# A change to a kernel

A Trainium2 kernel in Tile for eight cores. Each change is traced through the code before it is run; then its result is given, and at the end why.

## The inputs

From the reference program:

~~~python
D_MODEL = 1024
BATCH = 1
SEQ = 512
DEPTH = 1
HEAD_DIM = 64
SB_HEADS = 8
SW_HEADS = 8
SW_KV_HEADS = 2
SW_GROUP = SW_HEADS // SW_KV_HEADS
WINDOW = 128
BLOCK = 128
D_FF = 4 * D_MODEL
PLE_DIM = 256
N_BUCKETS = 32
MAX_DISTANCE = 128
EPS = 1e-6
SB_W = SB_HEADS * HEAD_DIM
SW_QW = SW_HEADS * HEAD_DIM
SW_KVW = SW_KV_HEADS * HEAD_DIM
IN_COLS = 3 * SB_W + SW_QW + 2 * SW_KVW + 2 * D_MODEL
kernel_name = "stick_breaking_swa_sink_hybrid_block"
_first_inputs = setup_float32
_narrow_inputs = setup_float32
_drawn_inputs = setup_float32
def setup_float32(seed: int = 0) -> dict:
    key = jax.random.key(0)
    ks = jax.random.split(key, 20)
    f32 = jnp.float32
    def nrm(k, shape, fan_in):
        return jax.random.normal(k, shape, f32) * (fan_in ** -0.5)
    return {
        "x": jax.random.normal(ks[0], (BATCH, SEQ, D_MODEL), f32),
        "p": jax.random.normal(ks[1], (DEPTH, BATCH, SEQ, PLE_DIM), f32),
        "w_in": nrm(ks[2], (DEPTH, D_MODEL, IN_COLS), D_MODEL),
        "w_up_a": nrm(ks[3], (DEPTH, SB_W, D_MODEL), SB_W),
        "w_up_b": nrm(ks[4], (DEPTH, SW_QW, D_MODEL), SW_QW),
        "w_o": nrm(ks[5], (DEPTH, D_MODEL, D_MODEL), D_MODEL),
        "w_ff1": nrm(ks[6], (DEPTH, D_MODEL, D_FF), D_MODEL),
        "w_ff2": nrm(ks[7], (DEPTH, D_FF, D_MODEL), D_FF),
        "w_pe": nrm(ks[8], (DEPTH, PLE_DIM, D_MODEL), PLE_DIM),
        "w_pg": nrm(ks[9], (DEPTH, D_MODEL, D_MODEL), D_MODEL),
        "g_mix": 1.0 + 0.01 * jax.random.normal(ks[10], (DEPTH, D_MODEL), f32),
        "g_mlp": 1.0 + 0.01 * jax.random.normal(ks[11], (DEPTH, D_MODEL), f32),
        "g_pe": 1.0 + 0.01 * jax.random.normal(ks[12], (DEPTH, D_MODEL), f32),
        "g_final": 1.0 + 0.01 * jax.random.normal(ks[13], (D_MODEL,), f32),
        "sinks": 0.5 * jax.random.normal(ks[14], (DEPTH, SW_HEADS), f32),
        "rel_bias": 0.5 * jax.random.normal(ks[15], (N_BUCKETS, SW_HEADS), f32),
    }
def setup_float32(seed=0):
    import zlib
    import numpy as np
    out = dict(_first_inputs(seed))
    spreads = {}
    factors = {}
    for name, (base, spread) in spreads.items():
        noise = np.random.default_rng([zlib.crc32(name.encode()), seed]).standard_normal(out[name].shape)
        drawn = base * np.exp(spread * noise) if base else spread * noise
        out[name] = __import__('jax').numpy.asarray(drawn.astype(out[name].dtype))
    for name, factor in factors.items():
        out[name] = (out[name] * factor).astype(out[name].dtype)
    return out
def setup_float32(seed=0):
    out = dict(_narrow_inputs(seed))
    wider = {'g_mix': 12.0, 'g_mlp': 7.61, 'g_pe': 12.0, 'g_final': 6.2, 'sinks': 12.0}
    for name, times in wider.items():
        mean = out[name].mean()
        out[name] = (mean + times * (out[name] - mean)).astype(out[name].dtype)
    return out
def setup_float32(seed=0):
    import zlib
    import numpy as np
    out = dict(_drawn_inputs(seed))
    spreads = {}
    factors = {'g_pe': 3.916}
    for name, (base, spread) in spreads.items():
        noise = np.random.default_rng([zlib.crc32(name.encode()), seed]).standard_normal(out[name].shape)
        drawn = base * np.exp(spread * noise) if base else spread * noise
        out[name] = __import__('jax').numpy.asarray(drawn.astype(out[name].dtype))
    for name, factor in factors.items():
        out[name] = (out[name] * factor).astype(out[name].dtype)
    return out
def setup_inputs():
    return {k: jnp.asarray(v).astype(jnp.bfloat16) for k, v in setup_float32(0).items()}
~~~

## The kernel

This version passes the check below.

~~~python
import math
import numpy as np
import ml_dtypes
from concourse import mybir
import concourse.bass as bass
from concourse.replica_groups import get_cc_xor_peer_info
BF = mybir.dt.bfloat16
F32 = mybir.dt.float32
ACT = mybir.ActivationFunctionType
ALU = mybir.AluOpType
ALLC = ("core_a", "core_b", "hbm")
NEG = -1e30
EPS = 1e-6
def input_shard_spec():
    return {
        "p": (None, None, ALLC, None),
        "w_ff1": (None, None, ALLC),
        "w_ff2": (None, ALLC, None),
        "sinks": (None, ALLC),
        "rel_bias": (None, ALLC),
    }
def _bucket_table():
    d = np.arange(128)
    df = np.maximum(d, 1).astype(np.float32)
    large = 16 + (np.log(df / np.float32(16)) / np.float32(math.log(8.0)) * np.float32(16)).astype(np.int32)
    large = np.minimum(large, 31)
    return np.where(d < 16, d, large)
def _consts():
    b = _bucket_table()
    c = np.zeros((33, 384), np.float32)
    for u in range(384):
        d = 255 - u
        if 0 <= d < 128:
            c[b[d], u] = 1.0
        else:
            c[32, u] = NEG
    return c
def kernel(tc, ins, outs):
    nc = tc.nc
    G = [list(range(8))]
    cst = _consts()
    cst_d = nc.inline_tensor(cst.astype(ml_dtypes.bfloat16))
    x_in = ins["x"][0]
    w_in = ins["w_in"][0].rearrange("(k p) n -> p k n", p=128)
    with (
        tc.sbuf_pool(name="sb", bufs=1) as sb,
        tc.tile_pool(name="dr", bufs=1, space=bass.MemoryType.DRAM) as dr,
        tc.psum_pool(name="psA", bufs=1) as psp,
    ):
        def ps(shape, bank, dt=F32, nm="ps"):
            return psp.tile(shape, dt, name=nm, tag=f"bank{bank}")
        g_send = [sb.tile([128, 8, 64], BF, name=f"g_send{m}") for m in range(2)]
        g_recv = [sb.tile([128, 8, 64], BF, name=f"g_recv{m}") for m in range(2)]
        o_send = sb.tile([128, 8, 64], BF, name="o_send")
        o_recv = sb.tile([128, 8, 64], BF, name="o_recv")
        NAG = 4
        h_send = [sb.tile([128, 2, 64], BF, name=f"h_send{j}") for j in range(NAG)]
        h_recv = [sb.tile([128, 8, 2, 64], BF, name=f"h_recv{j}") for j in range(NAG)]
        RSP = ((0, 0, 4), (0, 4, 4), (1, 0, 4), (1, 4, 2), (1, 6, 2))
        r_send = [sb.tile([128, 8, n, 32], BF, name=f"r_send{j}") for j, (_, _, n) in enumerate(RSP)]
        r_recv = [sb.tile([128, 8, n, 32], BF, name=f"r_recv{j}") for j, (_, _, n) in enumerate(RSP)]
        f_recv = [sb.tile([128, 8, 256], BF, name=f"f_recv{j}") for j in range(4)]
        shared = [*g_recv, o_recv, *h_recv, *r_recv, *f_recv]
        with tc.collective(replica_groups=G, shared_outs=[t[:] for t in shared], sems=16) as cc:
            sem_g0, sem_g1, sem_o, *rest = cc.sems
            sem_h, sem_r, sem_f = rest[0:4], rest[4:9], rest[9:13]
            ms = tc.manual_schedule(engines={mybir.EngineType.PE, mybir.EngineType.Activation, mybir.EngineType.DVE, mybir.EngineType.SP, mybir.EngineType.Pool})
            ms.__enter__()
            junk = sb.tile([128, 512], BF, name="junk")
            nc.vector.memset(junk[:], 0.0)
            dmy = sb.tile([128, 1], F32, name="dmy")
            nc.vector.memset(dmy[:], 0.0)
            wp = ps([128, 512], 0, nm="wp")
            def warm(n, c=512):
                for _ in range(n):
                    nc.tensor.matmul(wp[:, 0:c], junk[:, 0:128], junk[:, 0:c], start=True, stop=True)
            xt = [sb.tile([128, 1024], BF, name=f"x{t}") for t in range(4)]
            cb = sb.tile([33, 384], BF, name="cb")
            gm8 = sb.tile([8, 128], BF, name="gm8")
            g16 = sb.tile([24, 128], BF, name="g16")
            rel4 = sb.tile([33, 1], BF, name="rel4")
            snk1 = sb.tile([1, 1], BF, name="snk1")
            wqk = sb.tile([128, 8, 256], BF, name="wqk")
            wv = sb.tile([128, 8, 128], BF, name="wv")
            wg = sb.tile([128, 8, 256], BF, name="wg")
            rb_ = ins["rel_bias"][:]
            nc.scalar.dma_start(out=gm8[:], in_=ins["g_mix"][0].rearrange("(k p) -> k p", p=128))
            nc.scalar.dma_start(out=cb[:], in_=cst_d[:])
            nc.scalar.activation(dmy[:], dmy[:], ACT.Softplus)
            def load_x(t):
                nc.sync.dma_start(out=xt[t][:], in_=x_in[t * 128:(t + 1) * 128, :])
            load_x(0)
            load_x(1)
            load_x(2)
            pid = nc.sync.partition_id()
            grp = pid // 4
            nc.sync.dma_start(out=wqk[:, :, 128:192], in_=w_in[:, :, bass.ds(pid * 64 + 512, 64)])
            nc.sync.dma_start(out=wqk[:, :, 192:256], in_=w_in[:, :, bass.ds(grp * 64 + 2048, 64)])
            load_x(3)
            nc.sync.dma_start(out=wqk[:, :, 0:64], in_=w_in[:, :, bass.ds(pid * 64, 64)])
            nc.sync.dma_start(out=wqk[:, :, 64:128], in_=w_in[:, :, bass.ds(pid * 64 + 1536, 64)])
            line = sb.tile([1, 384], BF, name="line")
            bias = sb.tile([128, 256], BF, name="bias")
            def affine(t, pat, cm, base, op, fill):
                nc.gpsimd.affine_select(out=t, in_=t, compare_op=op, fill=fill, base=base, pattern=pat, channel_multiplier=cm)
            identt = sb.tile([128, 128], BF, name="identt")
            nc.gpsimd.memset(identt[:], 0.0)
            affine(identt[:], [[-1, 128]], 1, 0, ALU.not_equal, 1.0)
            ident = identt[:]
            identf = sb.tile([128, 128], F32, name="identf")
            hm = sb.tile([128, 1], F32, name="hm")
            epsc = sb.tile([128, 1], F32, name="epsc")
            nc.gpsimd.memset(epsc[:], EPS)
            nc.gpsimd.memset(hm[:], -0.5)
            fold = sb.tile([128, 128], F32, name="fold")
            ones = sb.tile([128, 128], BF, name="ones")
            msk = sb.tile([128, 128], BF, name="msk")
            tri = sb.tile([128, 128], BF, name="tri")
            negs = sb.tile([128, 128], BF, name="negs")
            nc.gpsimd.dma_start(out=rel4[0:32], in_=rb_)
            nc.gpsimd.memset(rel4[32:33], 1.0)
            nc.gpsimd.memset(ones[:], 1.0)
            flip = sb.tile([128, 128], BF, name="flip")
            def pool_consts():
                nc.gpsimd.memset(msk[:], 0.0)
                affine(msk[:], [[1, 128]], -1, 0, ALU.is_gt, NEG)
                nc.gpsimd.memset(tri[:], -1.0)
                affine(tri[:], [[-1, 128]], 1, 0, ALU.is_ge, 0.0)
                nc.gpsimd.memset(negs[:], -1.0)
                nc.gpsimd.memset(flip[:], 0.0)
                affine(flip[:], [[1, 128]], 1, -127, ALU.not_equal, 1.0)
            def pool_late():
                nc.gpsimd.tensor_copy(identf[:], ident)
                nc.gpsimd.memset(fold[:], 0.0)
                for b in (0, 32, -32, 64, -64, 96, -96):
                    affine(fold[:], [[-1, 128]], 1, b, ALU.not_equal, 1.0)
            def rsqrt_col(dst, ss, n, tagn):
                mean = sb.tile([n, 1], F32, name="mean" + tagn)
                nc.vector.tensor_scalar(mean[:], ss, 1.0 / 1024, EPS, ALU.mult, ALU.add)
                nc.gpsimd.tensor_tensor(dst, mean[:], hm[0:n], ALU.pow)
            gv4 = sb.tile([128, 32], F32, name="gv4")
            hT = sb.tile([128, 8, 512], BF, name="hT")
            ss0 = sb.tile([128, 4], F32, name="ss0")
            r0 = sb.tile([128, 4], F32, name="r0")
            mean0 = sb.tile([128, 4], F32, name="mean0")
            sq0 = sb.tile([128, 1024], BF, name="sq0")
            qT = sb.tile([128, 512], BF, name="qT")
            kT = sb.tile([128, 512], BF, name="kT")
            dg0 = [sb.tile([128, 128], BF, name=f"dg0{t}") for t in range(4)]
            gvp0 = ps([128, 8], 1, BF, nm="gvp0")
            kp = ps([128, 512], 7, nm="kp")
            qp = ps([128, 384], 6, nm="qp")
            tps = [[ps([128, 4, 128], 2 + 2 * (t % 2) + hf, nm=f"tp{t}") for hf in range(2)] for t in range(4)]
            def cs(t, n=1):
                return slice(t * 128, (t + n) * 128)
            def square(t):
                nc.scalar.activation(sq0[:], xt[t][:], ACT.Square, accum_out=ss0[:, t:t + 1])
                nc.gpsimd.tensor_scalar(mean0[:, t:t + 1], ss0[:, t:t + 1], 1.0 / 1024, EPS, ALU.mult, ALU.add)
                nc.gpsimd.tensor_tensor(r0[:, t:t + 1], mean0[:, t:t + 1], hm[:], ALU.pow)
            def diag(t):
                nc.vector.tensor_scalar(dg0[t][:], ident, r0[:, t:t + 1], None, ALU.mult)
            def transp(t):
                for k in range(8):
                    nc.tensor.matmul(tps[t][k // 4][:, k % 4, :], xt[t][:, cs(k)], ident, start=True, stop=True, skip_group_check=True)
            def evac(t, hf):
                h4 = slice(hf * 4, hf * 4 + 4)
                nc.vector.tensor_tensor(hT[:, h4, cs(t)], tps[t][hf][:], gv4[:, h4].unsqueeze(2).to_broadcast([128, 4, 128]), ALU.mult)
            def evac_act(t, hf):
                for k in range(4):
                    kk = hf * 4 + k
                    nc.scalar.mul(hT[:, kk, cs(t)], tps[t][hf][:, k, :], gv4[:, kk:kk + 1])
            def proj(dst, w, t, o=None):
                o = t if o is None else o
                for k in range(8):
                    nc.tensor.matmul(dst[:, cs(o)], w[:, k], hT[:, k, cs(t)], start=(k == 0), stop=(k == 7), skip_group_check=True)
            for t in range(3):
                square(t)
            wq_, wk_ = wqk[:, :, 0:128], wqk[:, :, 128:256]
            rb = sb.tile([128, 512], BF, name="rb")
            hTs = sb.tile([128, 8, 512], BF, name="hTs")
            def scale_h(eng, k):
                eng.tensor_tensor(hTs[:, k], hT[:, k], rb[:], ALU.mult)
            warm(6)
            nc.tensor.transpose(gvp0[:, 0:8], gm8[:], ident[0:8, 0:8])
            nc.vector.tensor_copy(gv4[:, 0:8], gvp0[:, 0:8])
            transp(0)
            evac(0, 0)
            evac(0, 1)
            transp(1)
            lp = ps([1, 384], 1, nm="lp")
            nc.tensor.matmul(lp[:], rel4[:], cb[:], start=True, stop=True)
            evac(1, 0)
            nc.vector.tensor_copy(line[:], lp[:])
            l_ = line[:]
            nc.sync.dma_start(out=bias[:], in_=bass.AP(tensor=l_.tensor, offset=l_.offset, ap=[list(l_.ap[0]), [1, 128], [1, 256]]))
            nc.sync.dma_start(out=snk1[:], in_=ins["sinks"][:])
            nc.sync.dma_start(out=wg[:], in_=w_in[:, :, bass.ds(pid * 256 + 2304, 256)])
            nc.sync.dma_start(out=wv[:, :, 0:64], in_=w_in[:, :, bass.ds(pid * 64 + 1024, 64)])
            nc.sync.dma_start(out=wv[:, :, 64:128], in_=w_in[:, :, bass.ds(grp * 64 + 2176, 64)])
            nc.sync.dma_start(out=g16[0:8], in_=ins["g_mlp"][0].rearrange("(k p) -> k p", p=128))
            nc.sync.dma_start(out=g16[8:16], in_=ins["g_pe"][0].rearrange("(k p) -> k p", p=128))
            nc.sync.dma_start(out=g16[16:24], in_=ins["g_final"][:].rearrange("(k p) -> k p", p=128))
            wab = sb.tile([128, 8, 1024], BF, name="wab")
            for ab, nm_ in enumerate(("w_up_a", "w_up_b")):
                wu = ins[nm_][0]
                for i in range(4):
                    nc.sync.dma_start(out=wab[:, 4 * ab + i, :], in_=bass.AP(tensor=wu.tensor, offset=wu.offset + i * 16 * 1024, ap=[[64 * 1024, 8], [1024, 16], [1, 1024]]))
            xo = sb.tile([64, 1024], BF, name="xo")
            wo = sb.tile([128, 8, 1024], BF, name="wo")
            wo_d = ins["w_o"][0].rearrange("(k p) n -> p k n", p=128)
            nc.sync.dma_start(out=wo[:, 0:4:2], in_=wo_d[:, 0:4:2])
            nc.sync.dma_start(out=wo[:, 4:8:2], in_=wo_d[:, 4:8:2])
            nc.sync.dma_start(out=wo[:, 1], in_=wo_d[:, 1])
            pt = sb.tile([64, 256], BF, name="pt")
            wpe = sb.tile([128, 2, 1024], BF, name="wpe")
            evac(1, 1)
            transp(2)
            evac(2, 0)
            evac_act(2, 1)
            square(3)
            pool_consts()
            for t in range(3):
                diag(t)
            proj(kp, wk_, 0)
            proj(kp, wk_, 1)
            transp(3)
            evac(3, 0)
            evac(3, 1)
            diag(3)
            proj(kp, wk_, 2)
            rbp = ps([128, 384], 2, nm="rbp")
            rbp3 = ps([128, 128], 1, nm="rbp3")
            for t in range(3):
                nc.tensor.matmul(rbp[:, cs(t)], ones[:], dg0[t][:], start=True, stop=True, skip_group_check=True)
            nc.scalar.copy(rb[:, 0:384], rbp[:])
            proj(qp, wq_, 0)
            proj(kp, wk_, 3)
            nc.tensor.matmul(rbp3[:], ones[:], dg0[3][:], start=True, stop=True, skip_group_check=True)
            nc.scalar.copy(rb[:, 384:512], rbp3[:])
            proj(qp, wq_, 1)
            proj(qp, wq_, 2)
            q3p = ps([128, 128], 0, nm="q3p")
            proj(q3p, wq_, 3, 0)
            nc.vector.tensor_tensor(kT[:], kp[:], rb[:], ALU.mult)
            for k in range(6, 8):
                scale_h(nc.gpsimd, k)
            pool_late()
            scale_h(nc.vector, 0)
            nc.vector.scalar_tensor_tensor(qT[:, 0:384], qp[:], 0.125, rb[:, 0:384], ALU.mult, ALU.mult)
            nc.vector.scalar_tensor_tensor(qT[:, 384:512], q3p[:], 0.125, rb[:, 384:512], ALU.mult, ALU.mult)
            for k in range(1, 6):
                scale_h(nc.vector, k)
            vt = sb.tile([128, 4, 128], BF, name="vt")
            vp = ps([128, 4, 128], 0, nm="vp")
            def value(t):
                for k in range(8):
                    nc.tensor.matmul(vp[:, t, :], hTs[:, k, cs(t)], wv[:, k, :], start=(k == 0), stop=(k == 7), skip_group_check=True)
            z = [ps([128, 512 - 128 * s], 2 + s, nm=f"z{s}") for s in range(4)]
            sc = [ps([128, 2, 256], 6 + j, nm=f"sc{j}") for j in range(2)]
            def sc_v(n):
                return sc[n // 2][:, n % 2, 128 if n == 0 else 0:256]
            for s in range(4):
                nc.tensor.matmul(z[s][:], kT[0:64, cs(s)], qT[0:64, s * 128:512], start=True, stop=False, skip_group_check=True)
                lo = 128 if s == 0 else 0
                nc.tensor.matmul(sc_v(s), qT[64:128, cs(s)], kT[64:128, (s - 1) * 128 + lo:(s + 1) * 128], start=(s % 2 == 0), stop=False, skip_group_check=True)
            skp = ps([128, 1], 1, nm="skp")
            snk = sb.tile([128, 1], F32, name="snk")
            for s in range(4):
                nc.tensor.matmul(z[s][:, 0:128], ident, msk[:], start=False, stop=True, skip_group_check=True)
            for n in range(4):
                lo = 128 if n == 0 else 0
                nc.tensor.matmul(sc_v(n), flip[:], bias[:, lo:256], start=False, stop=True, skip_group_check=True)
            nc.tensor.matmul(skp[:], ones[0:1, :], snk1[:], start=True, stop=True)
            for t in range(2):
                value(t)
            spt = [sb.tile([128, 512 - 128 * s], BF, name=f"sp{s}") for s in range(4)]
            for s in range(4):
                nc.scalar.activation(spt[s][:], z[s][:], ACT.Softplus)
            mx = sb.tile([128, 4], F32, name="mx")
            nc.vector.reduce_max(mx[:, 0:1], sc[0][:, 0, 128:256], axis=mybir.AxisListType.X)
            nc.vector.reduce_max(mx[:, 1:2], sc[0][:, 1, :], axis=mybir.AxisListType.X)
            nc.vector.reduce_max(mx[:, 2:4], sc[1][:], axis=mybir.AxisListType.X)
            nc.vector.tensor_copy(snk[:], skp[:])
            nm = sb.tile([128, 4], F32, name="nm")
            nc.vector.tensor_scalar(nm[:], mx[:], snk[:, 0:1], -1.0, ALU.max, ALU.mult)
            gps = [ps([128, 512], 1 - m, nm=f"gp{m}") for m in range(2)]
            def gate(m, ks):
                for k in ks:
                    nc.tensor.matmul(gps[m][:], wg[:, k, cs(m)], hTs[:, k, :], start=(k == 0), stop=(k == 7))
            for s in range(3, -1, -1):
                for jb in range(3, s - 1, -1):
                    nc.tensor.matmul(z[s][:, (jb - s) * 128:], tri[:] if jb == s else negs[:], spt[jb][:], start=False, stop=True, skip_group_check=True)
            nc.vector.tensor_copy(vt[:, 0:2], vp[:, 0:2])
            for t in range(2, 4):
                value(t)
            gate(0, range(2))
            e = sb.tile([128, 4, 256], BF, name="e")
            den = sb.tile([128, 4], F32, name="den")
            es = sb.tile([128, 4], F32, name="es")
            rd = sb.tile([128, 4], F32, name="rd")
            pr = sb.tile([128, 4, 256], BF, name="pr")
            prT = sb.tile([128, 8, 128], BF, name="prT")
            at = [sb.tile([128, 512 - 128 * s], BF, name=f"at{s}") for s in range(4)]
            nc.scalar.activation(es[:], nm[:], ACT.Exp, bias=snk[:, 0:1])
            for n in range(4):
                lo = 128 if n == 0 else 0
                nc.scalar.activation(e[:, n, lo:256], sc_v(n), ACT.Exp, bias=nm[:, n:n + 1], accum_out=den[:, n:n + 1])
            for s in range(4):
                nc.scalar.activation(at[s][:], z[s][:], ACT.Exp)
            ptp = ps([128, 8, 128], 6, BF, nm="ptp")
            def sw_add(n):
                nc.vector.tensor_tensor(den[:, n:n + 1], den[:, n:n + 1], es[:, n:n + 1], ALU.add)
            def sw_rec(n):
                nc.vector.reciprocal(rd[:, n:n + 1], den[:, n:n + 1])
            def sw_mul(n):
                lo = 128 if n == 0 else 0
                nc.vector.tensor_scalar(pr[:, n, lo:256], e[:, n, lo:256], rd[:, n:n + 1], None, ALU.mult)
                for b in range(lo // 128, 2):
                    nc.tensor.transpose(ptp[:, 2 * n + b, :], pr[:, n, b * 128:(b + 1) * 128], ident)
            sw_add(0)
            sw_rec(0)
            sw_add(1)
            sw_mul(0)
            sw_rec(1)
            sw_add(2)
            sw_mul(1)
            sw_rec(2)
            sw_add(3)
            sw_mul(2)
            sw_rec(3)
            gate(0, range(2, 3))
            sw_mul(3)
            nc.vector.tensor_copy(vt[:, 2:4], vp[:, 2:4])
            g16p = ps([128, 24], 3, BF, nm="g16p")
            nc.tensor.transpose(g16p[:], g16[:], ident[0:24, 0:24])
            gate(0, range(3, 5))
            nc.vector.tensor_copy(prT[:, 1:8], ptp[:, 1:8])
            ob = ps([128, 512], 7, nm="ob")
            for n in range(4):
                if n > 0:
                    nc.tensor.matmul(ob[64:128, cs(n)], vt[:, n - 1, 64:128], prT[:, 2 * n, :], start=True, stop=False, skip_group_check=True)
                nc.tensor.matmul(ob[64:128, cs(n)], vt[:, n, 64:128], prT[:, 2 * n + 1, :], start=(n == 0), stop=True, skip_group_check=True)
            oa = ps([128, 512], 2, nm="oa")
            for s in range(4):
                nc.tensor.matmul(oa[0:64, s * 128:], vt[:, s, 0:64], at[s][:], start=(s == 0), stop=(s == 3), skip_group_check=True)
            nc.vector.tensor_copy(o_send[64:128].rearrange("p a b -> p (a b)"), ob[64:128, :])
            o_trig = nc.scalar.copy(o_send[0:64].rearrange("p a b -> p (a b)"), oa[0:64, :])
            nc.vector.tensor_copy(gv4[:, 8:32], g16p[:])
            gate(0, range(5, 8))
            g_trig0 = nc.scalar.activation(g_send[0][:].rearrange("p a b -> p (a b)"), gps[0][:], ACT.Tanh, scale=0.5)
            gate(1, range(8))
            def after(dma, trig):
                tc.add_manual_dep(dma.ins, trig.ins.name, mybir.DependencyInfo(mybir.DependencyClass.Sync, mybir.DependencyReason.DATA), reason="after the exchange")
            inc = cc.remote_dma_broadcast_einops(o_recv[:], o_send[:], remote_sem=sem_o, rearrange="R (j d) S f -> S (R d) j f", sizes={"d": 16})
            cc.wait_inc(sem_o, inc, acquire=[o_recv[:]])
            wf1 = sb.tile([128, 8, 512], BF, name="wf1")
            wf1_d = ins["w_ff1"][0].rearrange("(k p) n -> p k n", p=128)
            after(nc.sync.dma_start(out=wo[:, 3], in_=wo_d[:, 3]), o_trig)
            after(nc.sync.dma_start(out=xo[:], in_=x_in[bass.ds(pid * 64, 64), :]), o_trig)
            after(nc.sync.dma_start(out=pt[:], in_=ins["p"][0, 0]), o_trig)
            for m in range(2):
                if m == 1:
                    after(nc.sync.dma_start(out=wo[:, 5], in_=wo_d[:, 5]), g_trig0)
                    g_trig = nc.scalar.activation(g_send[m][:].rearrange("p a b -> p (a b)"), gps[m][:], ACT.Tanh, scale=0.5)
                inc = cc.remote_dma_broadcast_einops(g_recv[m][:], g_send[m][:], remote_sem=(sem_g0, sem_g1)[m], rearrange="R p S f -> S p R f")
                cc.wait_inc((sem_g0, sem_g1)[m], inc, acquire=[g_recv[m][:]])
            after(nc.sync.dma_start(out=wo[:, 7], in_=wo_d[:, 7]), g_trig)
            wpe_d = ins["w_pe"][0].rearrange("(k p) n -> p k n", p=128)
            after(nc.sync.dma_start(out=wpe[:, 0], in_=wpe_d[:, 0]), g_trig)
            after(nc.sync.dma_start(out=wf1[:, 0:2], in_=wf1_d[:, 0:2]), g_trig)
            yab = [[ps([128, 4, 64], (3, 4, 0, 2)[2 * par + ab], nm="yab") for ab in range(2)] for par in range(2)]
            xp = [ps([128, 128], b_, nm=f"xp{b_}") for b_ in (6, 1, 7, 5)]
            mg = sb.tile([128, 8, 64], BF, name="mg")
            t1 = sb.tile([128, 8, 64], BF, name="t1")
            t2 = sb.tile([128, 8, 64], BF, name="t2")
            def up(par):
                c = slice(par, 8, 2)
                for ab, t_ in enumerate((t1, t2)):
                    y = yab[par][ab]
                    for m in range(par, 8, 2):
                        for j in range(4):
                            nc.tensor.matmul(y[:, m // 2, :], wab[:, 4 * ab + j, cs(m)], o_recv[:, 4 * ab + j, :], start=(j == 0), stop=(j == 3), skip_group_check=True)
                    nc.vector.scalar_tensor_tensor(t_[:, c], g_recv[par][:, 4 * ab:4 * ab + 4], 1.0, y[:], ALU.add, ALU.mult)
                nc.vector.tensor_tensor(mg[:, c], t1[:, c], t2[:, c], ALU.add)
            def wo_mm(mm, ks):
                for k in ks:
                    last = nc.tensor.matmul(xp[mm // 2][:, (mm % 2) * 64:(mm % 2 + 1) * 64], wo[:, k, cs(mm)], mg[:, k, :], start=(k == 0 and mm % 2 == 0), stop=(k == 7), skip_group_check=True)
                return last
            up(0)
            up(1)
            xop = ps([128, 10, 64], 3, BF, nm="xop")
            for k in range(8):
                nc.tensor.transpose(xop[:, k, :], xo[:, cs(k)], ident[0:64, 0:64])
            for k in range(2):
                nc.tensor.transpose(xop[:, 8 + k, :], pt[:, cs(k)], ident[0:64, 0:64])
            def wf1_scale(k):
                nc.vector.tensor_scalar(wf1[:, k], wf1[:, k], gv4[:, 8 + k:9 + k], None, ALU.mult)
            xoT = sb.tile([128, 512], BF, name="xoT")
            pT = sb.tile([128, 2, 64], BF, name="pT")
            nc.scalar.copy(xoT[:], xop[:, 0:8].rearrange("p a b -> p (a b)"))
            nc.scalar.mul(pT[:], xop[:, 8:10], 0.5)
            x1 = sb.tile([128, 8, 64], F32, name="x1")
            x1f = x1[:].rearrange("p a b -> p (a b)")
            def x1_piece(hf):
                c = slice(hf * 128, hf * 128 + 128)
                nc.vector.scalar_tensor_tensor(x1f[:, c], xp[hf][:], 0.5, xoT[:, c], ALU.mult, ALU.add)
            def wo_even(hf):
                for k in (0, 2, 4, 6):
                    for mm in (2 * hf, 2 * hf + 1):
                        wo_mm(mm, (k,))
            for hf in range(3):
                wo_even(hf)
            for hf in range(NAG):
                if hf == 2:
                    wo_even(3)
                for mm in range(hf * 2, hf * 2 + 2):
                    b_mm = wo_mm(mm, (1, 3, 5))
                    if mm == 1:
                        after(nc.sync.dma_start(out=wf1[:, 2:4], in_=wf1_d[:, 2:4]), b_mm)
                    if mm == 3:
                        after(nc.sync.dma_start(out=wf1[:, 4:6], in_=wf1_d[:, 4:6]), b_mm)
                    b_mm = wo_mm(mm, (7,))
                c = slice(hf * 128, hf * 128 + 128)
                h_trig = nc.vector.scalar_tensor_tensor(h_send[hf][:].rearrange("p a b -> p (a b)"), xp[hf][:], 0.5, xoT[:, c], ALU.mult, ALU.add)
                inc = cc.remote_dma_broadcast_einops(h_recv[hf][:], h_send[hf][:], remote_sem=sem_h[hf], repeat="R p m f -> S p R m f")
                cc.wait_inc(sem_h[hf], inc, acquire=[h_recv[hf][:]])
                if hf == 1:
                    x1_piece(0)
            after(nc.sync.dma_start(out=wf1[:, 6:8], in_=wf1_d[:, 6:8]), h_trig)
            after(nc.sync.dma_start(out=wpe[:, 1], in_=wpe_d[:, 1]), h_trig)
            wf1_scale(0)
            x1_piece(3)
            x1_piece(2)
            wf1_scale(1)
            x1_piece(1)
            wf1_scale(2)
            wf1_scale(3)
            wf2 = sb.tile([128, 4, 1024], BF, name="wf2")
            after(nc.sync.dma_start(out=wf2[:], in_=ins["w_ff2"][0].rearrange("(k p) n -> p k n", p=128)), h_trig)
            wpg = sb.tile([128, 8, 1024], BF, name="wpg")
            wpg_d = ins["w_pg"][0].rearrange("(k p) n -> p k n", p=128)
            after(nc.sync.dma_start(out=wpg[:, 0:2], in_=wpg_d[:, 0:2]), h_trig)
            for k in (2, 4):
                after(nc.sync.dma_start(out=wpg[:, k:k + 2], in_=wpg_d[:, k:k + 2]), h_trig)
            gfb = sb.tile([128, 256], BF, name="gfb")
            gf_ = ins["g_final"][:]
            def qp_(q):
                return slice(32 * q, 32 * q + 32), slice(256 * q, 256 * q + 256)
            def ta(a):
                return slice(32 * a, 32 * a + 32)
            peh = sb.tile([128, 2, 256], BF, name="peh")
            pep = ps([128, 2, 256], 4, nm="pep")
            xq = [ps([128, 256], b_, nm=f"xq{b_}") for b_ in (3, 6)]
            def pe_mm(k):
                for dst, stop in ((pep, True), (None, False)):
                    for a in range(2):
                        d = pep[:, a, :] if dst is not None else xq[a]
                        for q in range(4):
                            p_, c_ = qp_(q)
                            nc.tensor.matmul(d[p_], pT[:, k, ta(a)], wpe[:, k, c_], start=(k == 0 and (a == 0 or not stop)), stop=(stop and k == 1), skip_group_check=True)
            pe_mm(0)
            sq1 = sb.tile([128, 512], BF, name="sq1")
            nc.scalar.activation(sq1[:], x1f, ACT.Square)
            pid_act = nc.scalar.partition_id()
            for k in range(4, 6):
                nc.vector.tensor_scalar(wf1[:, k], wf1[:, k], gv4[:, 8 + k:9 + k], None, ALU.mult)
            hp = [ps([128, 512], b_, nm=f"hp{m}") for m, b_ in enumerate((2, 5, 0, 7))]
            hid = [sb.tile([128, 512], BF, name=f"hid{m}") for m in range(4)]
            rl = [sb.tile([128, 512], BF, name=f"rl{m}") for m in range(4)]
            for k in range(6):
                for m in range(4):
                    nc.tensor.matmul(hp[m][:], wf1[:, k, cs(m)], h_recv[k // 2][:, :, k % 2, :], start=(k == 0), stop=False, skip_group_check=True)
            wf1_scale(6)
            wf1_scale(7)
            ssb = ps([128, 64], 1, nm="ssb")
            for k in range(8):
                nc.tensor.matmul(ssb[:], ones[:], sq1[:, k * 64:(k + 1) * 64], start=(k == 0), stop=(k == 7))
            x1m = sb.tile([128, 4, 32], F32, name="x1m")
            x1h, x1l = [sb.tile([128, 4, 32], BF, name=nm_) for nm_ in ("x1h", "x1l")]
            rr = sb.tile([128, 64], F32, name="rr")
            nc.vector.tensor_scalar(rr[:], ssb[:], 1.0 / 1024, EPS, ALU.mult, ALU.add)
            nc.vector.tensor_tensor(x1m[:], x1[:, 4:8, 32:64], rr[:, 32:64].unsqueeze(1).to_broadcast([128, 4, 32]), ALU.mult)
            nc.vector.tensor_copy(x1h[:], x1m[:])
            nc.vector.tensor_tensor(x1l[:], x1m[:], x1h[:], ALU.subtract)
            for m in range(4):
                for k in range(6, 8):
                    nc.tensor.matmul(hp[m][:], wf1[:, k, cs(m)], h_recv[k // 2][:, :, k % 2, :], start=False, stop=(k == 7), skip_group_check=True)
                nc.scalar.activation(rl[m][:], hp[m][:], ACT.Relu)
                nc.vector.tensor_tensor(hid[m][:], rl[m][:], rl[m][:], ALU.mult)
                if m == 1:
                    pe_mm(1)
                    nc.scalar.copy(peh[:], pep[:])
            nc.vector.reciprocal(rr[:], rr[:])
            fbk = ((4, 1), (2, 5), (0, 7), (4,), (1, 2))
            def ff2(j):
                a, m0, n = RSP[j]
                if j < 4:
                    fp = [ps([128, 2, 256], b_, nm="fp") for b_ in fbk[j]]
                    dst = [fp[i // 2][:, i % 2, :] for i in range(n)]
                    first = [i % 2 == 0 for i in range(n)]
                else:
                    fp = [ps([128, 256], b_, nm="fp") for b_ in fbk[j]]
                    dst = [f[:] for f in fp]
                    first = [True] * n
                if j == 0:
                    order = [(i, k) for i in range(n) for k in range(2)] + [(i, k) for k in (2, 3) for i in range(n)]
                else:
                    order = [(i, k) for i in range(n) for k in range(4)]
                for i, k in order:
                    h_ = hid[k][:].rearrange("p (s t) -> p s t", t=64)[:, :, ta(a)]
                    nc.tensor.matmul(dst[i], wf2[:, k, cs(m0 + i)], h_, start=(k == 0 and first[i]), stop=(k == 3), skip_group_check=True)
                def view(i0, n_):
                    return r_send[j][:, :, i0:i0 + n_, :].rearrange("p s m f -> p m s f")
                def src(f):
                    return f[:].rearrange("p m (s f) -> p m s f", f=32)
                cp = None
                if j < 3:
                    nc.scalar.copy(view(0, 2), src(fp[0]))
                    if j < 2:
                        cp = nc.vector.tensor_copy(view(2, 2), src(fp[1]))
                    else:
                        nc.scalar.copy(view(2, 2), src(fp[1]))
                elif j == 3:
                    nc.scalar.copy(view(0, 2), src(fp[0]))
                else:
                    nc.vector.tensor_copy(r_send[j][:, :, 0, :], fp[0][:].rearrange("p (s f) -> p s f", f=32))
                    nc.scalar.copy(r_send[j][:, :, 1, :], fp[1][:].rearrange("p (s f) -> p s f", f=32))
                inc = cc.remote_dma_broadcast_einops(r_recv[j][:], r_send[j][:], remote_sem=sem_r[j], rearrange="R p S m f -> S p R m f")
                cc.wait_inc(sem_r[j], inc, acquire=[r_recv[j][:]])
                return cp
            x2b = [sb.tile([128, 8, 32], BF, name=f"x2b{a}") for a in range(2)]
            sq2 = [sb.tile([128, 8, 4, 32], BF, name=f"sq2{a}") for a in range(2)]
            tmp = [sb.tile([128, 8, 32], F32, name=f"tmp{a}") for a in range(2)]
            x2g = [sb.tile([128, 8, 32], BF, name=f"x2g{a}") for a in range(2)]
            rsum = [sb.tile([128, 4, 32], F32, name=f"rsum{j}") for j in range(3)]
            def rrb(j):
                a, _, n = RSP[j]
                return rr[:, ta(a)].unsqueeze(1).to_broadcast([128, n, 32])
            def msl(j):
                return slice(RSP[j][1], RSP[j][1] + RSP[j][2])
            def red_sum(j):
                nc.vector.tensor_reduce(rsum[j][:], r_recv[j][:].rearrange("p r m f -> p m f r"), axis=mybir.AxisListType.X, op=ALU.add)
            def red_mm(j, xr, first=True):
                for r in range(8):
                    nc.tensor.matmul(xr[:], ident, r_recv[j][:, r], start=(r == 0 and first), stop=(r == 7))
            def red_tmp(j, xr):
                a = RSP[j][0]
                nc.vector.tensor_tensor(tmp[a][:, msl(j)], xr, rrb(j), ALU.mult)
            def red_x2(j):
                a = RSP[j][0]
                nc.vector.tensor_tensor(x2b[a][:, msl(j)], tmp[a][:, msl(j)], x1[:, msl(j), ta(a)], ALU.add)
            def red_sq(a, m0, m1):
                nc.scalar.activation(sq2[a][:, m0:m1], x2b[a][:, m0:m1].unsqueeze(2).to_broadcast([128, m1 - m0, 4, 32]), ACT.Square)
            def red_g(a, m0, m1):
                nc.gpsimd.tensor_tensor(x2g[a][:, m0:m1], x2b[a][:, m0:m1], gv4[:, 16 + m0:16 + m1].unsqueeze(2).to_broadcast([128, m1 - m0, 32]), ALU.mult)
            lg = [ps([128, 256], b_, nm=f"lg{b_}") for b_ in (0, 7)]
            def lg_mm(a, k):
                for q in range(4):
                    p_, c_ = qp_(q)
                    nc.tensor.matmul(lg[a][p_, :], x2g[a][:, k, :], wpg[:, k, c_], start=(k == 0), stop=(k == 7), skip_group_check=True)
            def xt_mm(a):
                for k in range(8):
                    nc.tensor.matmul(xq[a][qp_(k // 2)[0], cs(k % 2)], x2b[a][:, k, :], ident, start=False, stop=True, skip_group_check=True)
            def ss_mm(a):
                for k in range(8):
                    nc.tensor.matmul(ss2[a][:], sq2[a][:, k].rearrange("p a b -> p (a b)"), ones[:, 0:1], start=(k == 0), stop=(k == 7))
            cp0 = ff2(0)
            after(nc.sync.dma_start(out=wpg[:, 6:8], in_=wpg_d[:, 6:8]), cp0)
            gcp = ff2(1)
            after(nc.sync.dma_start(out=gfb[:], in_=bass.AP(tensor=gf_.tensor, offset=gf_.offset, ap=[[256, 4], [0, 32], [1, 256]])), gcp)
            ff2(2)
            red_sum(0)
            red_tmp(0, rsum[0][:])
            red_x2(0)
            red_g(0, 0, 4)
            ff2(3)
            red_sq(0, 0, 4)
            red_sum(1)
            red_tmp(1, rsum[1][:])
            red_x2(1)
            red_g(0, 4, 8)
            ff2(4)
            red_sq(0, 4, 8)
            red_sum(2)
            xr4 = ps([128, 4, 32], 5, nm="xr4")
            for i in range(2):
                c = slice(2 * i, 2 * i + 2)
                nc.tensor.matmul(xr4[:, c], ident, x1h[:, c], start=(i == 0), stop=False, skip_group_check=True)
                nc.tensor.matmul(xr4[:, c], ident, x1l[:, c], start=False, stop=False, skip_group_check=True)
            for k in range(8):
                lg_mm(0, k)
            r3 = [sb.tile([128, 1], F32, name=f"r3{a}") for a in range(2)]
            mean2 = [sb.tile([128, 1], F32, name=f"mean2{a}") for a in range(2)]
            def rms2(a):
                nc.vector.tensor_scalar(mean2[a][:], ss2[a][:], 4.0 / 1024, 4 * EPS, ALU.mult, ALU.add)
                nc.gpsimd.tensor_tensor(r3[a][:], mean2[a][:], hm[:], ALU.pow)
            ss2 = [ps([128, 1], 2, nm="ss2a"), None]
            ss_mm(0)
            rms2(0)
            red_tmp(2, rsum[2][:])
            red_x2(2)
            red_g(1, 0, 4)
            for j in (3, 4):
                for r in range(8):
                    nc.tensor.matmul(xr4[:, 2 * j - 6:2 * j - 4], ident, r_recv[j][:, r], start=False, stop=(r == 7), skip_group_check=True)
            nc.vector.tensor_tensor(x2b[1][:, 4:8], xr4[:], rr[:, 32:64].unsqueeze(1).to_broadcast([128, 4, 32]), ALU.mult)
            sqb = sb.tile([128, 8, 32], BF, name="sqb")
            nc.vector.tensor_tensor(sqb[:], x2b[1][:], x2b[1][:], ALU.mult)
            red_g(1, 4, 8)
            xt_mm(0)
            th, tp_, yb, yg, sq3 = [[sb.tile([128, 256], BF, name=f"{nm_}{a}") for a in range(2)] for nm_ in ("th", "tp_", "yb", "yg", "sq3")]
            ss3, rt4, r4 = [[sb.tile([128, 1], F32, name=f"{nm_}{a}") for a in range(2)] for nm_ in ("ss3", "rt4", "r4")]
            ss3p = [ps([128, 1], b_, nm="ss3p") for b_ in (5, 1)]
            def tanh(a):
                nc.scalar.activation(th[a][:], lg[a][:], ACT.Tanh, scale=r3[a][:, 0:1])
            def y_out(a):
                nc.vector.tensor_tensor(yb[a][:], tp_[a][:], xq[a][:], ALU.add)
            def y_gate(a):
                nc.vector.tensor_tensor(tp_[a][:], th[a][:], peh[:, a], ALU.mult)
            def y_sq(a):
                nc.vector.scalar_tensor_tensor(sq3[a][:], yb[a][:], 1.0, yb[a][:], ALU.mult, ALU.mult, accum_out=ss3[a][:])
                nc.tensor.matmul(ss3p[a][:], fold[:], ss3[a][:], start=True, stop=True)
            def y_gf(a):
                nc.vector.tensor_tensor(yg[a][:], yb[a][:], gfb[:], ALU.mult)
            def y_rms(a):
                nc.scalar.activation(rt4[a][:], ss3p[a][:], ACT.Sqrt, scale=1.0 / 1024, bias=epsc[:, 0:1])
                nc.vector.reciprocal(r4[a][:], rt4[a][:])
                for h in range(2):
                    p_ = slice(64 * h, 64 * h + 64)
                    if h == 0:
                        nc.vector.tensor_scalar(f_recv[2 * a + h][p_, 0], yg[a][p_], r4[a][p_, 0:1], None, ALU.mult)
                    else:
                        nc.scalar.mul(f_recv[2 * a + h][p_, 0], yg[a][p_], r4[a][p_, 0:1])
            tanh(0)
            y_gate(0)
            lg_mm(1, 0)
            ss2[1] = ps([128, 1], 4, nm="ss2b")
            for k in range(8):
                for q in range(4):
                    nc.tensor.matmul(ss2[1][qp_(q)[0], :], sqb[:, k, :], ones[:, 0:1], start=(k == 0), stop=(k == 7), skip_group_check=True)
            rms2(1)
            y_out(0)
            for k in range(1, 8):
                lg_mm(1, k)
            xt_mm(1)
            y_sq(0)
            y_gf(0)
            tanh(1)
            nc.scalar.activation(dmy[:], th[1][:, 0:1], ACT.Sqrt, scale=0.0)
            rsqrt_col(r4[0][:], ss3p[0][:], 128, "d")
            y_gate(1)
            y_out(1)
            def f_half(h):
                p_ = slice(64 * h, 64 * h + 64)
                nc.vector.tensor_scalar(f_recv[h][p_, 0], yg[0][p_], r4[0][p_, 0:1], None, ALU.mult)
            f_half(0)
            y_sq(1)
            f_half(1)
            y_gf(1)
            y_rms(1)
            ms.__exit__(None, None, None)
            for arm in tc.SwitchCoreId([mybir.EngineType.Pool], n=128):
                r = arm.logical % 8
                if r != 0:
                    info = get_cc_xor_peer_info(arm.logical, r)
                    for j in range(4):
                        p_ = slice(64 * (j % 2), 64 * (j % 2) + 64)
                        cc.remote_dma(f_recv[j][p_, r], f_recv[j][p_, 0], remote_sem=sem_f[j], pid=info.peer_pid, routing_id=info.peer_routing_id, dma_engine_mask=info.peer_dma_mask)
                else:
                    tot = 0
                    for q in range(1, 8):
                        tot += bin(get_cc_xor_peer_info(arm.logical + q, q).peer_dma_mask).count("1")
                    for j in range(4):
                        p_ = slice(64 * (j % 2), 64 * (j % 2) + 64)
                        cc.wait_inc(sem_f[j], tot, acquire=[f_recv[j][p_]])
            o_ = outs[0][0]
            for j in range(4):
                a, h = j // 2, j % 2
                for q in range(2):
                    eng, who = (nc.sync, pid) if q == 0 else (nc.scalar, pid_act)
                    od = bass.AP(tensor=o_.tensor, offset=o_.offset + a * 32 * 1024 + h * 512 + q * 256, ap=[[1024, 32], [64 * 1024, 8], [1, 256]])
                    p0 = 64 * h + 32 * q
                    eng.dma_start(out=od, in_=f_recv[j][p0:p0 + 32], cond=(who == 0))
~~~

## The check

Each version is built for the chip and then run in the instruction-level simulator with its race detector on. The run must end, and the outputs must be finite and agree with the reference within bounds. A version can fail by a data race, a semaphore race, a deadlock, NaN or inf, wrong values, a read of memory that it has not written, or a refusal by the build. The simulator fills memory that was never written with NaN and refuses most reads of bytes that still belong to an earlier tile. Tile gives a tile its slot at its first write; tiles of one tag take their slots in the order in which the code first writes them, while other ready work may be reordered; a deadlock over slots is found when the kernel is built. The race detector takes semaphore waits and drains, with what follows from them, as order. Queue order serves between TensorE's matmuls and transposes, except in the row-tile case below; on another engine it does not order a compute instruction's write after an earlier compute instruction's read, whatever the distance. It also counts as data races, when nothing orders them, two engines on one PSUM bank and 32-partition quadrant, reads included; two matmuls from different row tiles of one tiling mode into one bank and quadrant; and two Pool instructions in which different Q7 cores both read or both write the same 16 partitions, the cores being counted from each operand's start partition. A wait on an engine's compute instruction covers its earlier compute instructions. Most reads of SBUF or PSUM bytes last written under another tensor's name are refused, padding included.

## Change 1, to the kernel above

~~~diff
--- before.py
+++ after.py
@@ -398,7 +398,7 @@
             xoT = sb.tile([128, 512], BF, name="xoT")
             pT = sb.tile([128, 2, 64], BF, name="pT")
             nc.scalar.copy(xoT[:], xop[:, 0:8].rearrange("p a b -> p (a b)"))
-            nc.scalar.mul(pT[:], xop[:, 8:10], 0.5)
+            nc.scalar.copy(pT[:], xop[:, 8:10])
             x1 = sb.tile([128, 8, 64], F32, name="x1")
             x1f = x1[:].rearrange("p a b -> p (a b)")
             def x1_piece(hf):
@@ -452,12 +452,10 @@
             pep = ps([128, 2, 256], 4, nm="pep")
             xq = [ps([128, 256], b_, nm=f"xq{b_}") for b_ in (3, 6)]
             def pe_mm(k):
-                for dst, stop in ((pep, True), (None, False)):
-                    for a in range(2):
-                        d = pep[:, a, :] if dst is not None else xq[a]
-                        for q in range(4):
-                            p_, c_ = qp_(q)
-                            nc.tensor.matmul(d[p_], pT[:, k, ta(a)], wpe[:, k, c_], start=(k == 0 and (a == 0 or not stop)), stop=(stop and k == 1), skip_group_check=True)
+                for a in range(2):
+                    for q in range(4):
+                        p_, c_ = qp_(q)
+                        nc.tensor.matmul(pep[p_, a, :], pT[:, k, ta(a)], wpe[:, k, c_], start=(k == 0 and a == 0), stop=(k == 1), skip_group_check=True)
             pe_mm(0)
             sq1 = sb.tile([128, 512], BF, name="sq1")
             nc.scalar.activation(sq1[:], x1f, ACT.Square)
@@ -490,6 +488,7 @@
                 if m == 1:
                     pe_mm(1)
                     nc.scalar.copy(peh[:], pep[:])
+            nc.scalar.activation(dmy[:], hid[3][:, 0:1], ACT.Sigmoid, scale=0.0)
             nc.vector.reciprocal(rr[:], rr[:])
             fbk = ((4, 1), (2, 5), (0, 7), (4,), (1, 2))
             def ff2(j):
@@ -560,7 +559,7 @@
                     nc.tensor.matmul(lg[a][p_, :], x2g[a][:, k, :], wpg[:, k, c_], start=(k == 0), stop=(k == 7), skip_group_check=True)
             def xt_mm(a):
                 for k in range(8):
-                    nc.tensor.matmul(xq[a][qp_(k // 2)[0], cs(k % 2)], x2b[a][:, k, :], ident, start=False, stop=True, skip_group_check=True)
+                    nc.tensor.matmul(xq[a][qp_(k // 2)[0], cs(k % 2)], x2b[a][:, k, :], ident, start=(k % 2 == 0), stop=True, skip_group_check=True)
             def ss_mm(a):
                 for k in range(8):
                     nc.tensor.matmul(ss2[a][:], sq2[a][:, k].rearrange("p a b -> p (a b)"), ones[:, 0:1], start=(k == 0), stop=(k == 7))
@@ -592,7 +591,7 @@
             r3 = [sb.tile([128, 1], F32, name=f"r3{a}") for a in range(2)]
             mean2 = [sb.tile([128, 1], F32, name=f"mean2{a}") for a in range(2)]
             def rms2(a):
-                nc.vector.tensor_scalar(mean2[a][:], ss2[a][:], 4.0 / 1024, 4 * EPS, ALU.mult, ALU.add)
+                nc.vector.tensor_scalar(mean2[a][:], ss2[a][:], 1.0 / 1024, EPS, ALU.mult, ALU.add)
                 nc.gpsimd.tensor_tensor(r3[a][:], mean2[a][:], hm[:], ALU.pow)
             ss2 = [ps([128, 1], 2, nm="ss2a"), None]
             ss_mm(0)
@@ -612,7 +611,7 @@
             ss3, rt4, r4 = [[sb.tile([128, 1], F32, name=f"{nm_}{a}") for a in range(2)] for nm_ in ("ss3", "rt4", "r4")]
             ss3p = [ps([128, 1], b_, nm="ss3p") for b_ in (5, 1)]
             def tanh(a):
-                nc.scalar.activation(th[a][:], lg[a][:], ACT.Tanh, scale=r3[a][:, 0:1])
+                nc.scalar.activation(th[a][:], lg[a][:], ACT.Sigmoid, scale=r3[a][:, 0:1])
             def y_out(a):
                 nc.vector.tensor_tensor(yb[a][:], tp_[a][:], xq[a][:], ALU.add)
             def y_gate(a):
~~~

### Trace

1. Hunks in order.
(a) `pT` becomes a plain copy of `xop[:, 8:10]` instead of a half-scaled one.
(b) `pe_mm` loses its second destination `xq[a]` (banks 3 and 6) and writes only `pep` (bank 4).
(c) A ScalarE `Sigmoid` on `hid[3][:, 0:1]` into `dmy` is added before the `rr` reciprocal.
(d) `xt_mm` gets `start=(k % 2 == 0)` on `xq[a]`.
(e) `rms2` uses `1.0 / 1024, EPS` instead of four times both.
(f) `tanh(a)` evaluates `Sigmoid` instead of `Tanh` into `th[a]`.

2. Algebra of (a), (b), (e), (f) together. Write P for p·w_pe, z for the normalised gate logit and ms for the mean square.
- Before: `pT` = p/2, so `pep` = P/2 and `xq` starts at P/2. `r3` = (4ms + 4·EPS)^-0.5 is half the inverse rms, so `th` = tanh(z/2). Then y = tanh(z/2)·P/2 + P/2 + x2 = P·sigmoid(z) + x2.
- After: `pep` = P, `r3` is the full inverse rms and `th` = sigmoid(z). `tp_` = sigmoid(z)·P, and `xq` holds x2 alone.
The two expressions are identical. `rms2` serves both values of `a`, and `ss2` sums 1024 squares per token in both: `sq2` repeats the 32 tokens four times across output rows, and the a=1 path writes four quadrants. The divisor 1024 therefore suits both halves. `Sigmoid` takes the scale `r3[a][:, 0:1]` in the operand form that `Tanh` used.

3. Does any other reader depend on the half scale of `pT` or `r3`? `pT` is read only in `pe_mm`, and `r3` only in `tanh(a)`. `peh` is read only in `y_gate`. The `g_send` gates keep `Tanh` with `scale=0.5` and the `ALU.add` of 1.0, a separate path. No stale factor remains.

4. Precision: the whole P term now passes through bf16 `peh`, `th` and `tp_`, where half of it previously sat in fp32 PSUM. Each rounding is about 2^-9 relative, on a term of order one. `yb` was already rounded to bf16 after the sum, so this adds error of the same size as existing roundings. ScalarE's sigmoid table is generated to a 40 ULP budget in the Trainium skill's "ScalarE: Activation LUTs", far below a bf16 step.

5. `pe_mm` by hand. At k=0, a=0, q=0..3 has start true and writes `pep` columns 0:256 of bank 4, one quadrant each. At a=1, start is false: columns 256:512 have bits cleared by the same quadrant's a=0 matmul, so the write overwrites. At k=1 no start occurs, both halves accumulate, and stop is true. The old expression with stop True gave start at k=0, a=0 as well, so `pep` is unchanged. `nc.scalar.copy(peh[:], pep[:])` still follows `pe_mm(1)`.

6. `xt_mm` by hand, a=0, bank 3. At k=0, quadrant 0, columns 0:128, start is true: that quadrant's bits over the bank are cleared and x2 is written. At k=1, quadrant 0, columns 128:256, start is false. Does this add to stale data? By the Trainium skill's "PSUM — Partial Sum Buffer", `first_mm` clears the whole 2 KiB bank on the quadrants written, and a later matmul overwrites where the bit is clear. Matmul k=0 set bits only on columns 0:128, so columns 128:256 are clear and k=1 overwrites.
At k=2, quadrant 1 starts anew; quadrant 0 is untouched because the output is 32 partitions (`x2b[a][:, k, :]` has 32 columns). At k=6 quadrant 3 starts, and k=7 overwrites its second half. All 128 by 256 entries are written exactly once, with no start clearing a group that must still accumulate. The a=1 trip is the same in bank 6.

7. Slots. `xq[0]` shares tag bank3 and `xq[1]` tag bank6; their first writes move from `pe_mm(0)` to `xt_mm(0)` and `xt_mm(1)`. Could another tile of those tags be first written in between, reversing the order? Later tiles are `hp` on 2, 5, 0, 7; `fbk` on 4, 1, 2, 5, 0, 7, 4, 1, 2; `ssb` 1; `xr4` 5; `lg` 0, 7; `ss2` 2, 4; `ss3p` 5, 1. None uses 3 or 6. The predecessors are `xop` (bank 3, read by the two ScalarE evacuations) and `xp[0]` (bank 6, read by the `h_send[0]` combine and `x1_piece(0)`). All those reads precede `xt_mm` in the code and depend on nothing after it, so no slot cycle forms.

8. Ordering lost with the removed matmuls: TensorE formerly waited on the `xop` and `xp[0]` readers at `pe_mm(0)`. Does another access rely on those waits? `pe_mm(0)` reads `pT`, written by ScalarE, and needs its own wait, which Tile derives from the tile access. The bank 3 and 6 waits move to the new first writes as the tiles' release dependencies. `y_out(0)` follows `xt_mm(0)` and `y_out(1)` follows `xt_mm(1)`, each reading `xq[a]` under the same name after its last write. While VectorE reads bank 3, `xt_mm(1)` writes bank 6, so there is no bank conflict. Every `xt_mm` matmul uses the full 128 contraction rows, so no two row tiles meet.

9. The added `dmy` activation. `hid[3][:, 0:1]` is written by VectorE in the m=3 trip, immediately before. ScalarE waits on it; that VectorE multiply waits only on `rl[3]`, issued earlier on ScalarE, so there is no cycle. The next ScalarE work is `ff2(0)`'s copy, which already needs `hid[3]` through TensorE. The operands are SBUF [128, 1] on both sides. `hid` is finite, so scale 0.0 gives 0.5, not NaN. `dmy` was last written by the `Softplus`, and its later `Sqrt` writer is on ScalarE too; Tile tracks that overwrite.

10. Hunk (a) legality: ScalarE reads bf16 PSUM and writes bf16 SBUF, as the `xoT` copy next to it does. On tables, one more function set is used, and the Trainium skill says the back end places a load before each activation that needs one; Softplus, Exp, Tanh, Sqrt, Sigmoid and the fillers stay under eight sets. SBUF does not grow.

11. Weighing: no fault was found. The riskiest new access is the odd-k `xt_mm` write without start. It is closed by `start=(k % 2 == 0)` clearing the same quadrant just before, with `cs(k % 2)` keeping the columns disjoint. The remaining risk is a small rounding increase against an unprinted tolerance. The forecast is a pass.

Verdict before the run: it passes the check (chance of passing: 91 in 100).

### Result

The version passed the check.

## Why change 1 passed

A near version read memory that it had not written, or went out of bounds:

~~~text
concourse.bass_interp.WorkerFailure: Worker process crashed during simulation: 1 (exit code 1), 2 (exit code 1), 3 (exit code 1), 4 (exit code 1), 5 (exit code 1), 6 (exit code 1), 7 (exit code 1), 8 (exit code 1)
Worker 1 raised RuntimeError: Attempt to read data for psum tensor xq6_797 (id: 42) accessed memory that's potentially conflicting with
- xp6_606 (line 51, id: 35)
(The other workers' errors are in this exception's `raised`, and on stderr.)
~~~

From that version to this one:

~~~diff
--- before.py
+++ after.py
@@ -560,5 +560,5 @@
             def xt_mm(a):
                 for k in range(8):
-                    nc.tensor.matmul(xq[a][qp_(k // 2)[0], cs(k % 2)], x2b[a][:, k, :], ident, start=(k == 0), stop=True, skip_group_check=True)
+                    nc.tensor.matmul(xq[a][qp_(k // 2)[0], cs(k % 2)], x2b[a][:, k, :], ident, start=(k % 2 == 0), stop=True, skip_group_check=True)
             def ss_mm(a):
                 for k in range(8):
~~~

The likeliest place to break was `xt_mm`. In the passing kernel `pe_mm(0)` opened each quadrant of `xq[a]` with a start; this change removes those matmuls, so `xt_mm` must clear the bits itself. The rule, from the Trainium skill's PSUM page: a start clears the bank only on the 32-partition quadrants it writes, and a matmul without start adds where a bit is still set.

With `start=(k % 2 == 0)`, k = 0, 2, 4, 6 open quadrants 0 to 3. Each odd k writes the other 128 columns, whose bits were just cleared, so it overwrites.

The near version used `start=(k == 0)` and opened quadrant 0 alone. In bank 6 the earlier `xp[0]` matmuls had set bits on columns 0:128 of all quadrants. The likely refused access is k=2 of `xt_mm(1)`, which would add to those columns in quadrant 1; the message names `xq6` against `xp6`, not the instruction.

That `xq3`, used earlier, is not named fits the code: its bank last held `xop`, written by bf16 transposes, which by the same page clear bits and set none. On the chip the near version would likely add old `xp6` values silently (not run).

The trace in hindsight. The forecast was right. Step 6 decided it: it took the starts quadrant by quadrant and showed that odd k finds clear bits in its own columns. The near version's message bears out that a start in quadrant 0 alone is not enough in bank 6. Step 4 rested on an unprinted tolerance, and step 10 on a table-set count whose full grouping is not printed; the pass shows only that the simulated outputs kept within the bounds and that the build refused nothing. It also settles the slot order in step 7 and the lost waits in step 8.

To carry over. When a removed matmul was the one that opened a PSUM accumulation, check that the next writer issues a start in every 32-partition quadrant it writes, not just once per bank, and ask what the bank's previous tile left in the bits.
